# A change to a kernel

A Trainium2 kernel in raw Bass. Each change is traced through the code before it is run; then its result is given, and at the end why.

## The inputs

From the reference program:

~~~python
D_MODEL = 1024
BATCH = 1
SEQ = 256
DEPTH = 1
DEC_BATCH = 8
DEC_SEQ = 1
PAST_LEN = 2048
PAGE_SIZE = 128
MLA_HEADS = 8
Q_LORA = 256
KV_LORA = 128
QK_NOPE = 128
QK_ROPE = 64
V_HEAD = 128
ROPE_THETA = 10000.0
ATTN_SCALE = (QK_NOPE + QK_ROPE) ** -0.5
Q_BLOCK = 128
GLA_HEADS = 4
GLA_DK = 128
GLA_DV = 256
GLA_RANK = 16
GLA_TAU = 16.0
GLA_CHUNK = 64
N_MEM = 256
MEM_HEADS = 4
MEM_HEAD_DIM = 128
N_EXPERTS = 32
TOP_K = 4
D_FF = 1024
SWIGLU_LIMIT = 7.0
SWIGLU_ALPHA = 1.702
EPS = 1e-6
MLA_V_WIDTH = MLA_HEADS * V_HEAD
GLA_K_WIDTH = GLA_HEADS * GLA_DK
GLA_V_WIDTH = GLA_HEADS * GLA_DV
MEM_WIDTH = MEM_HEADS * MEM_HEAD_DIM
IN_SPLITS = (Q_LORA, KV_LORA, QK_ROPE, GLA_K_WIDTH, GLA_K_WIDTH, GLA_V_WIDTH, GLA_V_WIDTH, GLA_RANK, D_MODEL, D_MODEL)
D_IN = Q_LORA + KV_LORA + QK_ROPE + 2 * GLA_K_WIDTH + 2 * GLA_V_WIDTH + GLA_RANK + 2 * D_MODEL
kernel_name = "hybrid_mla_gla_moe_decode_step"
~~~

The reference program's inputs, by name, type and shape:

~~~text
x_prompt: float32 [1, 256, 1024]
x_sample: float32 [8, 1, 1024]
cache_kv_latent: float32 [1, 160, 128, 128]
cache_k_rope: float32 [1, 160, 128, 64]
state_gla: float32 [1, 8, 4, 128, 256]
cache_mem_k: float32 [1, 8, 256, 4, 128]
cache_mem_v: float32 [1, 8, 256, 4, 128]
page_table: int32 [8, 16]
mem_prompt: float32 [1, 256, 1024]
g_attn: float32 [1, 1024]
w_in: float32 [1, 1024, 5584]
g_q: float32 [1, 256]
g_kv: float32 [1, 128]
w_uq: float32 [1, 256, 1536]
w_uk: float32 [1, 128, 8, 128]
w_uv: float32 [1, 128, 8, 128]
w_a2: float32 [1, 16, 512]
b_a: float32 [1, 512]
g_gla: float32 [1, 256]
w_o_mla: float32 [1, 1024, 1024]
w_o_gla: float32 [1, 1024, 1024]
w_out: float32 [1, 1024, 1024]
g_mem: float32 [1, 1024]
w_mk: float32 [1, 1024, 512]
w_mv: float32 [1, 1024, 512]
g_cross: float32 [1, 1024]
w_mq: float32 [1, 1024, 512]
w_mo: float32 [1, 512, 1024]
g_ffn: float32 [1, 1024]
w_router: float32 [1, 1024, 32]
b_router: float32 [1, 32]
w_gate_up: float32 [1, 32, 1024, 2048]
b_gate_up: float32 [1, 32, 2048]
w_down: float32 [1, 32, 1024, 1024]
b_down: float32 [1, 32, 1024]
g_final: float32 [1024]
~~~

## The kernel

This version passes the check below. Parts that the changes do not touch are left out, as marked.

~~~python
from contextlib import ExitStack
import numpy as np
import concourse.bass as bass
from concourse import mybir
ALU = mybir.AluOpType
ACT = mybir.ActivationFunctionType
F32 = mybir.dt.float32
I32 = mybir.dt.int32
U32 = mybir.dt.uint32
AX = mybir.AxisListType.X
P = 128
D = 1024
KC = D // P
PROMPT, SAMPLE = 256, 8
T = PROMPT + SAMPLE
TILES = [(0, 128), (128, 128), (256, 8)]
H_MLA, NOPE, ROPE, LORA = 8, 128, 64, 128
H_GLA, DK, DV, CH = 4, 128, 256, 64
NCH = PROMPT // CH
H_MEM, NMEM = 4, 256
NE, TOPK, DFF = 32, 4, 1024
CAP = 64
SEATS = CAP - SAMPLE
# ... lines 24 to 26 left out
ATTN_SCALE = float((NOPE + ROPE) ** -0.5)
MEM_SCALE = float(P ** -0.5)
# ... lines 29 to 34 left out
GAINS = {"g_attn": 0, "g_mem": 8, "g_cross": 16, "g_ffn": 24, "g_final": 32, "g_q": 40, "g_kv": 42, "g_gla": 43, "b_a": 45}
N_GAINS = 49
CONSTS = {}
for _name, _n in [("ident", 128), ("ones", 128), ("count", 64), ("seat", 1), ("before", 128), ("rot", 128), ("cos", T), ("sin", T),
                  ("carry", PROMPT), ("causal", 384), ("upto", 64), ("spread", 128),
                  ("within", 2), ("pick", 8 * 32)]:
    CONSTS[_name] = (sum(n for _, n in CONSTS.values()), _n)
N_CONST = sum(n for _, n in CONSTS.values())
# ... lines 43 to 48 left out
def constants():
# ... lines 50 to 65 left out
    pos = np.concatenate([np.arange(PROMPT), np.full(SAMPLE, PAST)]).astype(f)
# ... lines 67 to 70 left out
    put("count", np.tile(np.concatenate([np.arange(SEATS), OWN_SEAT + np.arange(SAMPLE)]).astype(f), (P, 1)))
# ... lines 72 to 98 left out
LI = {n: i for i, n in enumerate(LIN)}
NORM_CHUNKS = {3: 2, 4: 1, 1: 1}
BY_CHUNK = ()
TURN = (["gains0", "gains1", "uk0", "uk1"] + [f"m{c}" for c in range(8)]
# ... lines 103 to 105 left out
        + [f"xk{b}_{g}" for b in range(8) for g in range(2)] + ["xp0", "xp1", "xst", "xp2", "xp3"]
        + ["cwt"])
TI = {n: i for i, n in enumerate(TURN)}
RING = [("in_a", "kr"), ("uq", "qr3"), ("mk", "mk3"), ("mv", "mv1"), ("gv0", "gv3"), ("gq", "gq3"), ("gk", "gk3"), ("gv1", "gv7"),
        ("uv", "uv7"), ("gg0", "gg3"), ("gg1", "gg7"), ("zm0", "zm3"), ("zm1", "zm7"), ("zg0", "zg3"), ("zg1", "zg7"),
        ("om0", "om3"), ("om1", "om7"), ("og0", "og3"), ("og1", "og7"), ("wo0", "wo3"), ("wo1", "wo7"), ("mq", "mq3"), ("mo", "mo7")]
RI = {n: i for i, (n, _) in enumerate(RING)}
# ... lines 113 to 120 stand in the diff
def build(nc, ins, outs, consts, gains):
    (x_prompt, x_sample, cache_lat, cache_rope, state_gla, mem_k_in, mem_v_in, page_table, mem_prompt, w_in,
     w_uq, w_uk, w_uv, w_a2, w_o_mla, w_o_gla, w_out, w_mk, w_mv, w_mq, w_mo,
     w_router, b_router, w_gate_up, b_gate_up, w_down, b_down) = ins
    (y_prompt, y_sample, o_lat_p, o_rope_p, o_state_p, o_memk_p, o_memv_p, o_lat_s, o_rope_s, o_state_s) = outs
    ctx = ExitStack()
    with ctx:
        sems = {}
        def S(name):
            if name not in sems:
                sems[name] = ctx.enter_context(nc.semaphore("s_" + name))
            return sems[name]
        def sb(name, n, dt=F32, p=P):
            return ctx.enter_context(nc.sbuf_tensor(name, [p, n], dt))
        B = [ctx.enter_context(nc.psum_tensor(f"bank{i}", [P, 512], F32)) for i in range(8)]
        TURN_BANKS, SCORE_BANK = [B[5], B[6]], B[7]
        SCORE_BANKS = [B[7], B[4]]
# ... lines 138 to 150 left out
        def slot(n):
            if n < RING_SLOTS:
                return ring[:, n * SLOT:(n + 1) * SLOT]
            o = {6: MOE_END, 7: 0, 8: MOE_END + SLOT, 9: MOE_END + 2 * SLOT}[n]
            return A[:, o:o + SLOT]
        def view(o, n, b=None):
            v = A[:, o:o + n]
            return v if b is None else v.rearrange("p (a b) -> p a b", b=b)
        X = ring[:, 4 * SLOT:6 * SLOT]
        def xview(o, n, b=None):
            v = X[:, o:o + n]
            return v if b is None else v.rearrange("p (a b) -> p a b", b=b)
# ... lines 163 to 174 left out
        rstd = small(T, T)
        past_max = small(4, 2)
        past_bias, past_sum, past_own, past_inv = (small(2) for _ in range(4))
# ... lines 178 to 183 left out
        def both_halves(keys, at, j, rows, c, block):
            v = keys[j][rows, 32 * c:32 * c + 32]
            return bass.AP(v.tensor, v.offset, [list(v.ap[0]), [at[j + 4] - at[j], 2], [block, 8], [1, 32]])
# ... lines 187 to 193 left out
        past = slot(3).rearrange("p (g n) -> p g n", g=2)
        q_blocks = past[:, 1, :].rearrange("p (g n) -> p g n", g=2)[:, :, 0:768].rearrange("p g (c j k) -> p g c j k", c=6, j=4)
        PAST_BANKS = [B[4], B[5], B[6], B[7]]
# ... lines 197 to 200 left out
        def lin_bank(name):
            return B[LI[name] % 4]
        def turn_bank(name):
            return B[7] if name == "cwt" else TURN_BANKS[TI[name] % 2]
# ... lines 205 to 217 left out
        def w_ready(eng, name):
            n = RI[name]
            eng.wait_ge(S(f"slot{RING_SLOT[n]}_loaded"), 16 * (len(before_in_slot(n)) + 1))
        x_tok = xview(0, 3072, D)
        m_tok = xview(3072, 2048, D)
# ... lines 223 to 225 left out
        X_BANK = [B[i] for i in (0, 1, 2, 3, 7, 4, 5, 6)]
# ... lines 227 to 235 left out
        QUERY_BLOCKS = [(1, slice(0, 256)), (0, slice(256, 384))]
# ... lines 237 to 245 left out
        v_tok = xview(0, 2048, D)
# ... lines 247 to 249 left out
        k_rows = slot(3)[0:64, 0:2048].rearrange("p (b n) -> p b n", b=SAMPLE)
        def row_parts(name):
# ... lines 252 to 254 left out
            if name == "ks":
                return [(ks_tok[32 * g:32 * g + SAMPLE, :], SAMPLE, (256 * g, 256 * g + 256)) for g in range(2)]
# ... lines 257 to 260 left out
            return [(vs_tok[32 * g:32 * g + SAMPLE, :], SAMPLE, (0, 512))]
        o_tok = view(12608, 2048, D)
# ... lines 263 to 276 left out
        hn_tok = view(4160, 3072, D)
# ... lines 278 to 284 left out
        hT = moe_buf(512, P)
        sel = moe_buf(3 * 2 * CAP, 2 * CAP)
        wsel = moe_buf(3 * 2 * CAP, 2 * CAP)
        pick_b = moe_buf(2 * CAP, CAP)
# ... lines 289 to 297 left out
        y_rows = moe_buf(1024)
# ... lines 299 to 303 left out
        weights = gate[:, 108:204].rearrange("p (t e) -> p t e", e=NE)
        top8 = up[:, 108:132].rearrange("p (t k) -> p t k", k=8)
        top_sum = up[:, 132:138]
        y_tok = view(4160, 3072, D)
        g_rows, y_junk, y_mean = slot(8)[:, 0:D], slot(9)[:, 0:3072].rearrange("p (i n) -> p i n", n=512), slot(8)[:, D:D + 16]
        Y_BANK = [[B[0], B[1]], [B[2], B[5]], [B[6], B[7]]]
        ROWS = [(tt, g) for g in range(2) for tt in range(3)]
        def row_bank(i):
            return B[5 + i % 3]
        def hn_part(i):
            tt, g = ROWS[i]
            n = TILES[tt][1]
# ... lines 316 to 320 left out
        def _(sp):
            def into(n, nk, cols):
                return slot(n)[:, 0:nk * cols].rearrange("p (c n) -> p c n", c=nk)
# ... lines 324 to 328 left out
            for half in range(2):
                for name, w, at in (("gv", w_in, C_GV), ("gg", w_in, C_GG), ("zm", w_in, C_ZM), ("zg", w_in, C_ZG),
                                    ("om", w_o_mla, 0), ("og", w_o_gla, 0), ("wo", w_out, 0)):
                    trunk[f"{name}{half}"] = (w_cols(w, at + 512 * half, 512), 8, 512)
            sp.dma_start(C[:], consts[:, 0:KEPT]).then_inc(S("units_loaded"), 16)
            sp.dma_start(gain_rows[0:N_GAINS, :], gains).then_inc(S("gains_loaded"), 16)
            for tt, (t0, n) in enumerate(TILES):
                src = x_prompt[0, t0:t0 + n, :] if tt < 2 else x_sample[:, 0, :]
                sp.dma_start(x_tok[0:n, tt, :], src).then_inc(S("x_loaded"), 16)
            for n, (name, _) in enumerate(RING):
                if name == "zm0":
                    sp.wait_ge(S("kv_sample"), 8)
                elif before_in_slot(n):
                    lin_full(sp, RING[before_in_slot(n)[-1]][1])
                src, nk, cols = trunk[name]
                sp.dma_start(into(RING_SLOT[n], nk, cols), src).then_inc(S(f"slot{RING_SLOT[n]}_loaded"), 16)
                if name == "in_a":
                    sp.dma_start(m_tok, mem_prompt[0].rearrange("(t p) d -> p t d", p=P)).then_inc(S("mem_loaded"), 16)
                    sp.dma_start(table, consts[:, KEPT:]).then_inc(S("const_loaded"), 16)
                    sp.dma_start(wuk, w_uk[0].rearrange("r h n -> r (h n)")).then_inc(S("uk_loaded"), 16)
            def load_expert(n, rows, used=None):
                if used is not None:
                    sp.wait_ge(S(f"slot{n}_used"), used)
                sp.dma_start(slot(n).rearrange("p (c n) -> p c n", n=rows.shape[-1]), rows).then_inc(S(f"slot{n}_loaded"), 16)
# ... lines 353 to 356 left out
            def down_of(e, h):
                if isinstance(e, int):
                    return w_down[0, e].rearrange("(h p c) n -> p h c n", p=P, h=2)[:, h]
                return w_down[0, bass.ds(e, 1)].rearrange("o (h p c) n -> p (o h) c n", p=P, h=2)[:, h]
            def load_gate_up(e, odd, used, first=0, last=4):
                for j in range(first, last):
                    load_expert(GATE_UP_SLOT[j][odd], gate_up_of(e, j), used)
            def load_down(e, used):
                for h in range(2):
                    load_expert(DOWN_SLOT[h], down_of(e, h), used)
            def loads_of_pass(p):
                load_gate_up(2, 0, p * (NE // 2 + 1) + 1)
                load_gate_up(3, 1, p * (NE // 2) + 1)
                load_down(1, p * N_DOWN + 1)
                with sp.Fori(1, NE // 4) as q:
                    load_gate_up(2 * q + 2, 0, p * (NE // 2 + 1) + q + 1, 0, 3)
                    load_down(2 * q, p * N_DOWN + 2 * q)
                    load_gate_up(2 * q + 2, 0, p * (NE // 2 + 1) + q + 1, 3, 4)
# ... lines 375 to 388 stand in the diff
            lin_full(sp, last_reader[1])
            load_expert(1, gate_up_of(0, 1))
            lin_full(sp, last_reader[2])
            load_expert(2, gate_up_of(0, 2))
            lin_full(sp, "xs")
            load_expert(6, gate_up_of(0, 3))
            lin_full(sp, "xpv1")
            load_expert(4, gate_up_of(1, 0))
            load_expert(5, gate_up_of(1, 1))
            lin_full(sp, last_reader[0])
            load_expert(0, gate_up_of(1, 2))
            sp.wait_ge(S("square_sums"), 5)
            sp.wait_ge(S("stored"), 16 * 7)
            load_expert(7, gate_up_of(1, 3))
            lin_full(sp, "lg")
            sp.wait_ge(S("rows_turned"), 6)
            for h in range(2):
                load_expert(DOWN_SLOT[h], down_of(0, h))
            loads_of_pass(0)
            sp.wait_ge(S("npass"), 1)
            npass = sp.value_load(whole[0:1, 0:1], min_val=1, max_val=MAX_PASS)
            with sp.If(npass > 1):
                with sp.Fori(1, npass) as p:
                    load_gate_up(0, 0, p * (NE // 2 + 1))
                    load_gate_up(1, 1, p * (NE // 2))
                    load_down(0, p * N_DOWN)
                    loads_of_pass(p)
            sp.wait_ge(S(f"slot{DOWN_SLOT[0]}_used"), npass * N_DOWN)
            r = GAINS["g_final"]
# ... lines 418 to 424 stand in the diff
        def _(pool):
            pool.dma_start(pages[0:16, 0:8].bitcast(I32), page_table.rearrange("b j -> j b"), allow_slow_non_contiguous=True)\
                .then_inc(S("pages_loaded"), 16)
            pool.wait_ge(S("x_loaded"), 48)
# ... lines 429 to 445 left out
            for n in range(16):
# ... lines 447 to 449 left out
                if n == 7:
                    turned(pool, "ckvt")
                    turned(pool, "krt")
                    for tt, (t0, m) in enumerate(TILES):
# ... lines 454 to 491 left out
            pool.wait_ge(S("y_rows"), 4)
            pool.dma_start(y_rows[0:32, :], b_down[0]).then_inc(S("b_down"), 16)
# ... lines 494 to 499 left out
        def _(pe):
# ... lines 501 to 506 left out
            def lin(name, parts, width, m=P):
                open_bank(name)
                for j, (l, r) in enumerate(parts):
                    mm = nc.tensor.matmul(lin_bank(name)[0:m, 0:width], l, r, start=(j == 0), stop=(j == len(parts) - 1))
                mm.then_inc(S("product_full"), 1)
            def turn(name, parts):
# ... lines 513 to 517 left out
                for at, src in parts:
                    k, m = src.shape[0], src.shape[-1]
                    r = src.base_partition()
                    mm = nc.tensor.transpose(turn_bank(name)[0:m, at:at + k], src, ident[r:r + k, r:r + k])
                mm.then_inc(S("turn_full"), 1)
            def norm(k, src, nchunk, width, groups=1):
                pe.wait_ge(S("squares"), squares_before(k) + 1)
                for g in range(groups):
                    for c in range(nchunk):
                        mm = nc.tensor.matmul(B[4 + g][:, 0:width], ones, src[:, (g * nchunk + c) * width:(g * nchunk + c + 1) * width],
                                              start=(c == 0), stop=(c == nchunk - 1))
                mm.then_inc(S("square_sums"), 1)
            def norm_chunk(k, c, width=T):
                pe.wait_ge(S("squares"), squares_before(k) + c + 1)
                mm = nc.tensor.matmul(B[4][:, 0:width], ones, squares[:, c * width:(c + 1) * width], start=(c == 0), stop=(c == KC - 1))
                if c == KC - 1:
                    mm.then_inc(S("square_sums"), 1)
            def w(name, nk, cols):
                return slot(RING_SLOT[RI[name]])[:, 0:nk * cols].rearrange("p (c n) -> p c n", c=nk)
            def project(names, ring_name, nk, cols, rhs, width=T, m=P, first=0):
                w_ready(pe, ring_name)
                for j, name in enumerate(names):
# ... lines 540 to 550 left out
            for c in range(KC):
                if c >= 6:
                    turned(pe, f"gains{c - 6}")
                for tt, (t0, n) in enumerate(TILES):
# ... lines 555 to 571 left out
            pe.wait_ge(S("rstd"), 1)
# ... lines 573 to 647 left out
            def early(*numbers):
                for n in numbers:
                    if n < len(EARLY):
                        group, at = [("gv0", 0), ("gq", 4), ("gk", 8), ("gv1", 12)][n // 4]
# ... lines 652 to 696 left out
            def pair_scores(k):
# ... lines 698 to 705 left out
                for qb, cols in QUERY_BLOCKS:
                    for odd in range(2):
                        half = slice(ROPE * odd, ROPE * odd + ROPE)
# ... lines 709 to 819 left out
            for tt in range(2):
                for pair in range(2):
                    name = f"go{2 * tt + pair}"
                    open_bank(name)
                    for h in (2 * pair, 2 * pair + 1):
                        at = DV * (h % 2)
# ... lines 826 to 851 left out
            for c in range(KC):
                project([f"wo{c}"], f"wo{c // 4}", 8, 512, mla_out, first=128 * (c % 4))
                pe.wait_ge(S(f"memory{c}"), 16)
                for g in range(2):
                    turn(f"xk{c}_{g}", [(NMEM * i + P * t, Kx[:, c, t, P * (2 * g + i):P * (2 * g + i) + P]) for i in range(2) for t in range(2)])
# ... lines 857 to 939 left out
            def turn_row_tile(i):
                tt, g = ROWS[i]
                t0, n = TILES[tt]
# ... lines 943 to 947 left out
            def keep_clock(n):
                for _ in range(n):
                    nc.tensor.transpose(B[3][:, 0:P], ident, ident)
# ... lines 951 to 956 left out
            for tt, (t0, n) in enumerate(TILES):
                mm = nc.tensor.matmul(B[4][0:n, tt:tt + 1], squares[:, t0:t0 + n], ones[:, 0:1], start=True, stop=True)
# ... lines 959 to 961 left out
            for tt, (t0, n) in enumerate(TILES):
# ... lines 963 to 971 left out
            nc.tensor.matmul(ranks[:, 0:2 * NE], con("before"), take_wide[:, NE:3 * NE], start=False, stop=False)
            nc.tensor.matmul(ranks[:, 2 * NE:3 * NE], ones, take[:, 0, :], start=False, stop=True).then_inc(S("product_full"), 1)
            lin_done(pe, "lt2")
            def gather(half, tiles=2):
                for k in range(4):
                    a = P * (k + 4 * half)
                    for tt, (_, n) in enumerate(TILES[:tiles]):
                        mm = nc.tensor.matmul(B[2 + 3 * half][:, P * k:P * k + P], hn_tok[0:n, tt, a:a + P], sel[0:n, tt, :], start=(tt == 0), stop=(tt == tiles - 1))
                mm.then_inc(S("gathered"), 1)
            def trunk_loads(n):
                return RING_SLOT.count(n)
            def gate_up_rows(first, last, e, p, q):
                for k in range(first, last):
                    n = GATE_UP_SLOT[k // 2][e]
                    if k % 2 == 0:
                        pe.wait_ge(S(f"slot{n}_loaded"), 16 * (p * (NE // 2 + 1 - e) + q + 1 + trunk_loads(n)))
                    for i in range(4):
                        a = 2 * DFF * (k % 2) + 512 * i
                        mm = nc.tensor.matmul(B[i // 2][CAP * (i % 2):CAP * (i % 2) + CAP, :], xg[:, k, CAP * e:CAP * e + CAP],
                                              slot(n)[:, a:a + 512], start=False, stop=(k == KC - 1))
                    if k % 2:
                        mm.then_inc(S(f"slot{n}_used"), 1)
            def bias_rows(e):
                for q in range(4):
                    nc.tensor.matmul(B[q // 2][CAP * (q % 2):CAP * (q % 2) + CAP, :], pick_b[32 * q:32 * q + 32, e, :], b_gu[32 * q:32 * q + 32, :],
                                     start=True, stop=False)
            def turn_hidden(n):
                pe.wait_ge(S("hidden"), n + 1)
# ... lines 1000 to 1019 stand in the diff
                for c in range(first, last):
                    if c >= 3:
                        pe.wait_ge(S("added"), 8 * m + c - 2)
                    nc.tensor.matmul(B[5 + c % 3][:, 0:T], y_rows[:, 128 * c:128 * c + 128], wselT, start=True, stop=True)\
# ... lines 1024 to 1027 left out
            def expert_pair(q, p, first, last=False):
# ... lines 1029 to 1035 left out
                gate_up_rows(0, 4, 0, p, q)
                if not first:
                    turn_hidden(n - 1)
                gate_up_rows(4, KC, 0, p, q)
                if first and isinstance(m, int):
                    pe.wait_ge(S("routed"), 1)
                    turn("cwt", [(t0, cw[0:n, tt, 0:32]) for tt, (t0, n) in enumerate(TILES)])
                if not first:
                    down_rows(n - 1, p, 2 * q - 1)
                banks_clipped(n + 1)
                bias_rows(1)
                gate_up_rows(0, 4, 1, p, q)
                turn_hidden(n)
# ... lines 1049 to 1055 stand in the diff
                    gather(0)
                pe.wait_ge(S("added"), 8 * m + 8)
                if not last:
                    gather(1)
                pe.wait_ge(S("weighted"), m + 1)
# ... lines 1061 to 1067 stand in the diff
            bias_rows(0)
            keep_clock(3)
            pe.wait_ge(S("rows_copied"), 6)
            lin_done(pe, "rk")
            pe.wait_ge(S("selected"), 1)
            gather(0, 3)
            gather(1, 3)
            def rows_of_residual(p):
                banks_clipped(p * NE + NE)
                pe.wait_ge(S("weights_copied"), p * (NE // 2) + (NE // 2 + 1))
                for c in range(KC):
                    for tt, (t0, n) in enumerate(TILES):
                        a = P * (c % 4)
                        nc.tensor.matmul(Y_BANK[tt][c // 4][0:n, a:a + P], h_T[:, c, t0:t0 + n], ident, start=(c % 4 == 0), stop=False,
                                         is_transpose=True)
            def add_to_rows(done):
                for tt, (t0, n) in enumerate(TILES):
                    for g in range(2):
                        mm = nc.tensor.matmul(Y_BANK[tt][g][0:n, :], wselT[:, t0:t0 + n], y_rows[:, 512 * g:512 * g + 512], start=False, stop=True)
                        if done:
                            mm.then_inc(S(done), 1)
            def experts(p):
                expert_pair(0, p, True)
                with pe.Fori(1, NE // 2 - 1) as q:
                    expert_pair(q, p, False)
# ... lines 1093 to 1099 stand in the diff
                with pe.Fori(1, npass) as p:
                    pe.wait_ge(S("y_rows"), p * (2 * NE) + 4)
                    pe.wait_ge(S("weights_copied"), p * (NE // 2) + 1)
                    add_to_rows(None)
                    pe.wait_ge(S("selected"), p * (NE // 2) + 1)
# ... lines 1105 to 1108 left out
            pe.wait_ge(S("y_rows"), npass * (2 * NE) + 4)
            pe.wait_ge(S("weights_copied"), npass * (NE // 2) + 1)
            add_to_rows("sum_rows")
            assert order == [len(LIN), len(TURN)]
        @block.scalar
        def _(act):
# ... lines 1115 to 1120 left out
            def out(name, dst, func=ACT.Copy, m=P, width=T, src=None, **kw):
# ... lines 1122 to 1124 left out
                nc.scalar.activation(dst, lin_bank(name)[0:m, 0:width] if src is None else src, func, **kw).then_inc(S("product_out"), 1)
            def gain(c, n, name):
                act.wait_ge(S("resid_added"), KC * n + c + 1)
                nc.scalar.activation(n_T[:, c, :], h_T[:, c, :], ACT.Copy, scale=gT[:, GAINS[name] + c:GAINS[name] + c + 1]).then_inc(S("gained"), 1)
# ... lines 1129 to 1134 left out
            def root(k, dst):
                act.wait_ge(S("inverse"), k)
                nc.scalar.activation(dst, dst, ACT.Sqrt).then_inc(S("rstd"), 1)
            turn_out("gains1", [(gT[:, 32:N_GAINS], P, (0, N_GAINS - 32))])
            turned(act, "gains0")
            for c in range(KC):
                act.wait_ge(S("x_turned"), c + 1)
                nc.scalar.activation(n_T[:, c, :], X_BANK[c][:, 0:T], ACT.Copy, scale=gT[:, GAINS["g_attn"] + c:GAINS["g_attn"] + c + 1])\
                    .then_inc(S("x_gained"), 1)
            def square_rows(i, src, n):
                nc.scalar.activation(square_junk[i][0:n, :], src, ACT.Square, scale=float(D ** -0.5), accum_out=row_sums[0:n, i:i + 1])\
                    .then_inc(S("token_sums"), 1)
            def root_of_rows(k, parts):
                act.wait_ge(S("inverse"), k)
                for cols, n in parts:
                    ins = nc.scalar.activation(row_sums[0:n, cols], row_sums[0:n, cols], ACT.Sqrt)
                ins.then_inc(S("rstd"), 1)
            act.wait_ge(S("x_loaded"), 48)
            for tt, (_, n) in enumerate(TILES):
                square_rows(tt, x_tok[0:n, tt, :], n)
            root_of_rows(1, [(slice(0, 2), P), (slice(2, 3), SAMPLE)])
# ... lines 1156 to 1158 left out
            root_of_rows(2, [(slice(3, 5), P)])
            turn_out("uk1", [(ukT[:, 512:1024], P, (0, 512))])
            for c in range(1, KC, 2):
                act.wait_ge(S("turn_full"), TI[f"m{c}"] + 1)
                nc.scalar.activation(memT[:, c, :], turn_bank(f"m{c}")[:, 0:NMEM], ACT.Copy, scale=gT[:, GAINS["g_mem"] + c:GAINS["g_mem"] + c + 1])\
# ... lines 1164 to 1166 left out
            root(3, rstd)
            out("mk0", memk[:, 0, :], width=NMEM)
            for h in range(H_MLA):
                out(f"qn{h}", big2[:, h, :])
                if h == 5:
                    root(4, rstd)
# ... lines 1173 to 1186 left out
            def past_exp(g):
                act.wait_ge(S("past_bias"), g + 1)
                nc.scalar.activation(past_own[:, g:g + 1], past_max[:, g, 1:2], ACT.Exp, bias=past_bias[:, g:g + 1], scale=ATTN_SCALE)
                nc.scalar.activation(past[:, g, :], past[:, g, :], ACT.Exp, bias=past_bias[:, g:g + 1], scale=ATTN_SCALE,
                                     accum_out=past_sum[:, g:g + 1]).then_inc(S("past_exp"), 1)
            def probs_out(g):
                for c in range(4):
                    if TI[f"P{g}_{c}"] % 2:
                        turn_out(f"P{g}_{c}", [(past[:, g, 512 * c:512 * c + 512], P, (0, 512))])
# ... lines 1196 to 1207 left out
            def early(*numbers):
                for n in numbers:
                    if n < len(EARLY):
                        group, c = EARLY[n][:2], int(EARLY[n][2])
                        dst = {"gv": gvT, "gq": gqT, "gk": gkT}[group]
                        out(EARLY[n], dst[:, c, :], scale=float(DK ** -0.5) if group == "gq" else 1.0)
# ... lines 1214 to 1221 left out
            def decay_step(u):
# ... lines 1223 to 1225 left out
                if u == 1:
                    link(nc.scalar.activation(gb, gb, ACT.Exp, scale=-1.0))
                if u == 2:
                    nc.scalar.activation(gb, gb, ACT.Ln, bias=1.0).then_inc(S("softplus"), 1)
                if u == 6:
                    act.wait_ge(S("cumulated"), 4)
                    nc.scalar.activation(ge[:, :, 0:PROMPT], gb[:, :, 0:PROMPT], ACT.Exp, scale=1.0 / 16)
                if u == 7:
                    nc.scalar.activation(ge[:, :, PROMPT:T], gla[:, :, PROMPT:T], ACT.Exp, scale=1.0 / 16).then_inc(S("decays"), 1)
                if u == 8:
                    act.wait_ge(S("to_chunk_end"), 4)
                    nc.scalar.activation(gtmp[:, :, 0:PROMPT], gtmp[:, :, 0:PROMPT], ACT.Exp, scale=1.0 / 16)
                if u == 9:
                    nc.scalar.activation(gb[:, :, 0:PROMPT], gb[:, :, 0:PROMPT], ACT.Exp, scale=-1.0 / 16).then_inc(S("k_factors"), 1)
# ... lines 1240 to 1243 left out
            def unit_exp(h):
                act.wait_ge(S("shifted"), h + 1)
                for qb, cols in QUERY_BLOCKS:
                    u = 2 * h + qb
                    ins = nc.scalar.activation(att[h % 2][:, cols], att[h % 2][:, cols], ACT.Exp, bias=nmx[:, u:u + 1],
                                               accum_out=nmx[:, 16 + u:17 + u])
# ... lines 1250 to 1279 left out
            nc.scalar.activation(gla_junk[:, 0:DV], SCORE_BANK[:, 0:DV], ACT.Square, accum_out=gla_sum[:, 8:9]).then_inc(S("o_sample_squared"), 1)
# ... lines 1281 to 1287 left out
            nc.scalar.activation(o_smp, SCORE_BANK[:, 0:DV], ACT.Copy, scale=gla_scale[:, 8:9]).then_inc(S("o_sample"), 1)
            for n in range(8):
                h, odd = n // 2, n % 2
                if n == 6:
                    out("gg6", silu_gg[:, 6, :], ACT.Silu)
                if odd == 0:
                    act.wait_ge(S(f"state_out{h}"), 32)
                out(f"kv{n}", states[:, h, odd:4:2, :], src=lin_bank(f"kv{n}")[:].rearrange("p (c v) -> p c v", c=2))
# ... lines 1296 to 1299 left out
            for n in range(4):
                tt, pair = n // 2, n % 2
                lin_full(act, f"go{n}")
                for j in range(2):
                    i = 2 * n + j
                    nc.scalar.activation(gla_junk[:, DV * i:DV * i + DV], lin_bank(f"go{n}")[:, DV * j:DV * j + DV], ACT.Square,
                                         accum_out=gla_sum[:, i:i + 1]).then_inc(S("gla_squared"), 1)
# ... lines 1307 to 1309 left out
            for c in range(KC):
                out(f"zm{c}", sig_zm[:, c, :], ACT.Sigmoid)
                if c == 3:
                    for h in range(H_GLA):
                        if TI[f"gt{h}"] % 2:
                            act.wait_ge(S("turn_full"), TI[f"gt{h}"] + 1)
                            for j in range(2):
                                ins = nc.scalar.activation(gla_out[:, 2 * h + j, 0:PROMPT], turn_bank(f"gt{h}")[:, DV * j:DV * j + DV], ACT.Copy,
                                                           scale=gT[:, GAINS["g_gla"] + j:GAINS["g_gla"] + j + 1])
# ... lines 1319 to 1326 left out
            for c in range(KC):
# ... lines 1328 to 1330 left out
                for g in range(2):
                    if TI[f"xk{c}_{g}"] % 2:
                        turn_out(f"xk{c}_{g}", [(KxT[c].rearrange("p a b -> p (a b)")[:, 512 * g:512 * g + 512], P, (0, 512))])
# ... lines 1334 to 1337 left out
            def memory_exp(h):
                act.wait_ge(S("x_shifted"), h + 1)
                for qb in range(2):
                    ins = nc.scalar.activation(xatt[h % 2][:, qb, :], SCORE_BANKS[h % 2][:, NMEM * qb:NMEM * qb + NMEM], ACT.Exp,
                                               bias=xshift[:, 2 * h + qb:2 * h + qb + 1], accum_out=xsum[:, 2 * h + qb:2 * h + qb + 1])
# ... lines 1343 to 1351 left out
            out("xs", xs, ACT.Exp, width=NMEM, bias=xshift[:, 8:9], accum_out=xsum[:, 8:9])
# ... lines 1353 to 1361 left out
            for g in range(2):
                out(f"xpv{g}", xov[g], width=512, scale=xinv[:, 8:9])
# ... lines 1364 to 1369 left out
            def row_tile_out(i):
# ... lines 1371 to 1373 left out
                nc.scalar.activation(dst, src, ACT.Copy, scale=rstd_tok[0:TILES[tt][1], tt:tt + 1]).then_inc(S("rows_copied"), 1)
# ... lines 1375 to 1381 left out
            nc.scalar.activation(rstd_tok[0:SAMPLE, 2:3], rstd_tok[0:SAMPLE, 2:3], ACT.Sqrt).then_inc(S("rstd"), 1)
            act.wait_ge(S("rstd"), 6)
# ... lines 1384 to 1387 left out
            nc.scalar.activation(weights, weights, ACT.Exp).then_inc(S("top_exp"), 1)
# ... lines 1389 to 1391 left out
            def gathered(g):
                places = CAP if isinstance(g, int) and g == 0 else SEATS
                for half in range(2):
                    act.wait_ge(S("gathered"), 2 * g + half + 1)
                    nc.scalar.copy(xg[:, 4 * half:4 * half + 4, :].rearrange("p k (e c) -> p k e c", e=2)[:, :, :, 0:places],
                                   B[2 + 3 * half][:].rearrange("p (k e c) -> p k e c", k=4, e=2)[:, :, :, 0:places]).then_inc(S("x_pair"), 1)
            def hidden_out(n):
                act.wait_ge(S("hidden_turned"), n + 1)
                nc.scalar.copy(hT.rearrange("p a b -> p (a b)"), B[3][:]).then_inc(S("hT"), 1)
            def sigmoid(n):
                act.wait_ge(S("gate"), n + 1)
# ... lines 1403 to 1409 stand in the diff
                    nc.scalar.copy(y_rows[CAP * odd:CAP * odd + CAP, 512 * half:512 * half + 512], B[4][CAP * half:CAP * half + CAP, :])\
                        .then_inc(S("y_rows"), 1)
            def expert_pair(q, p, first, last=False):
                m = p * (NE // 2) + q
                n = 2 * m
# ... lines 1415 to 1421 left out
                if not last:
                    gathered(m + 1)
                act.wait_ge(S("weights_turned"), m + 1)
                nc.scalar.copy(wselT, B[6][:, 0:T]).then_inc(S("weights_copied"), 1)
                down_out(p, 2 * q, 0)
            def experts(p):
                gathered(p * (NE // 2))
                expert_pair(0, p, True)
                with act.Fori(1, NE // 2 - 1) as q:
# ... lines 1431 to 1434 left out
            experts(0)
            act.wait_ge(S("npass"), 1)
            npass = act.value_load(whole[0:1, 0:1], min_val=1, max_val=MAX_PASS)
            with act.If(npass > 1):
# ... lines 1439 to 1453 stand in the diff
            V = nc.vector
            steps = [0]
            def link(ins):
                steps[0] += 1
# ... lines 1458 to 1469 left out
            def scale_by_rms(k, src, dst, gain, nchunk, width, dim, rs, groups=1):
                dve.wait_ge(S("square_sums"), k - 1)
                for g in range(groups):
                    ins = V.tensor_scalar(rs[:, g, 0:width], B[4 + g][:, 0:width], 1.0 / dim, EPS, ALU.mult, ALU.add)
                link(ins)
                V.reciprocal(rs[:, :, 0:width], rs[:, :, 0:width]).then_inc(S("inverse"), 1)
                dve.wait_ge(S("rstd"), k)
# ... lines 1477 to 1483 left out
            def inverse_of_squares(k, dim, rs):
                dve.wait_ge(S("square_sums"), k - 1)
                link(V.tensor_scalar(rs, B[4][:, 0:T], 1.0 / dim, EPS, ALU.mult, ALU.add))
                V.reciprocal(rs, rs).then_inc(S("inverse"), 1)
                dve.wait_ge(S("rstd"), k)
# ... lines 1489 to 1514 left out
            inverse_of_rows_at_start(3, [(slice(0, 2), P), (slice(2, 3), SAMPLE)])
            dve.wait_ge(S("square_sums"), 1)
            link(V.tensor_copy(rstd2[:, 0, :], B[4][:, 0:T]))
# ... lines 1518 to 1522 left out
            inverse_of_rows_at_start(5, [(slice(3, 5), P)])
            dve.wait_ge(S("rstd"), 2)
# ... lines 1525 to 1536 left out
            scale_by_rms(3, cq, cq, "g_q", 2, T, 256, rstd)
# ... lines 1538 to 1542 left out
            scale_by_rms(4, ckvT[:, None, :], ckvT[:, None, :], "g_kv", 1, T, LORA, rstd)
# ... lines 1544 to 1566 left out
            for odd in range(2):
                half = slice(64 * odd, 64 * odd + 64)
                V.tensor_tensor(own_rope[half, :, odd:8:2], q_pairs[half, :, PROMPT:T].rearrange("p j b -> p b j"),
                                bc(krT[half, PROMPT:T, None], [64, 8, 4]), ALU.mult).then_inc(S("q_sample"), 1)
            lin_done(dve, "mk1")
            lin_full(dve, "qb")
            for g in range(2):
                V.tensor_copy(q_blocks[:, g, 0:4, :, 0:8], lin_bank("qb")[:, 0:256].rearrange("p (c h b) -> p c b h", c=4, b=8)[:, :, 4 * g:4 * g + 4, :])
                for odd in range(2):
                    ins = V.tensor_copy(q_blocks[:, g, 4:6, :, odd:8:2],
                                        lin_bank("qb")[:, 256 + 64 * odd:320 + 64 * odd].rearrange("p (c j b) -> p c b j", c=2, b=8)[:, :, 4 * g:4 * g + 4, :])
# ... lines 1578 to 1587 left out
            def probs_out(g):
                for c in range(4):
                    if TI[f"P{g}_{c}"] % 2 == 0:
                        turn_out(f"P{g}_{c}", [(past[:, g, 512 * c:512 * c + 512], P, (0, 512))])
# ... lines 1592 to 1773 left out
            def keys_turned(c):
                for g in range(2):
                    if TI[f"xk{c}_{g}"] % 2 == 0:
                        turn_out(f"xk{c}_{g}", [(flat(KxT[c])[:, 512 * g:512 * g + 512], P, (0, 512))])
            add_to_residual(evacuated("wo", big2), keys_turned)
            V.memset(xq_wide, 0.0).then_inc(S("x_wide"), 1)
            inverse_of_squares(5, D, rstd2[:, 0, :])
# ... lines 1781 to 1826 left out
            V.memset(y_rows, 0.0).then_inc(S("y_rows"), 4)
# ... lines 1828 to 1835 left out
            V.tensor_scalar(rstd_tok[:, 0:2], B[4][:, 0:2], 1.0 / D, EPS, ALU.mult, ALU.add)
            link(V.tensor_scalar(rstd_tok[0:SAMPLE, 2:3], B[4][0:SAMPLE, 2:3], 1.0 / D, EPS, ALU.mult, ALU.add))
            V.reciprocal(rstd_tok[:, 0:2], rstd_tok[:, 0:2])
            V.reciprocal(rstd_tok[0:SAMPLE, 2:3], rstd_tok[0:SAMPLE, 2:3]).then_inc(S("inverse"), 1)
            dve.wait_ge(S("rstd"), 6)
            for tt, (_, n) in enumerate(TILES):
# ... lines 1842 to 1848 left out
            for tt, (_, n) in enumerate(TILES):
# ... lines 1850 to 1853 left out
            V.tensor_tensor(weights, logits[:, :, PADS:], bc(top8[:, :, 0:1], [P, 3, NE]), ALU.subtract).then_inc(S("top_shifted"), 1)
            by_place = [P, 3, 2, CAP]
            def one_hots(ranks):
                V.tensor_tensor(sel.rearrange("p t (e c) -> p t e c", e=2), bc(con("count")[:, None, None, 0:CAP], by_place),
# ... lines 1858 to 1861 left out
            def pick_bias(eye):
                V.tensor_copy(pick_b, bc(eye.rearrange("p (e o) -> p e o", o=1), [P, 2, CAP])).then_inc(S("bias_picked"), 1)
# ... lines 1864 to 1871 left out
            link(V.tensor_tensor(weights, weights, take, ALU.mult))
            link(V.tensor_reduce(top_sum[:, 0:3], weights, AX, ALU.add))
            link(V.tensor_scalar(top_sum[:, 0:3], top_sum[:, 0:3], 0.5, None, ALU.max))
            link(V.reciprocal(top_sum[:, 3:6], top_sum[:, 0:3]))
            V.tensor_tensor(cw[:, :, 0:NE], weights, bc(top_sum[:, 3:6, None], [P, 3, NE]), ALU.mult).then_inc(S("routed"), 1)
# ... lines 1877 to 1881 left out
            link(V.tensor_scalar(cnts[0:1, 33:34], cnts[0:1, 32:33], float(SEATS), 1.0, ALU.is_gt, ALU.add))
            for j in range(2, MAX_PASS):
                link(V.scalar_tensor_tensor(out=cnts[0:1, 32 + j:33 + j], in0=cnts[0:1, 32:33], scalar=float(SEATS * j), in1=cnts[0:1, 31 + j:32 + j],
                                            op0=ALU.is_gt, op1=ALU.add))
            V.tensor_copy(whole[0:1, 0:1], cnts[0:1, 31 + MAX_PASS:32 + MAX_PASS]).then_inc(S("npass"), 1)
            def add_scattered(m, first, last):
                for c in range(first, last):
                    dve.wait_ge(S("scattered"), 8 * m + c + 1)
                    V.tensor_tensor(h_T[:, c, :], h_T[:, c, :], B[5 + c % 3][:, 0:T], ALU.add).then_inc(S("added"), 1)
            def hidden(n, p, q, odd):
                dve.wait_ge(S(f"slot{GATE_UP_SLOT[3][odd]}_used"), p * (NE // 2 + 1 - odd) + q + 1)
                V.tensor_scalar(gate, B[0][:], 7.0, None, ALU.min).then_inc(S("gate"), 1)
                V.tensor_scalar(up, B[1][:], 7.0, -7.0, ALU.min, ALU.max).then_inc(S("up_clipped"), 1)
# ... lines 1895 to 1900 left out
            def expert_pair(q, p, first, last=False):
# ... lines 1902 to 1911 left out
                if not last:
# ... lines 1913 to 1916 left out
                add_scattered(m, 0, KC)
                hidden(2 * m + 1, p, q, 1)
                pick_bias(cureye[:, 2:4])
            def experts(p):
                expert_pair(0, p, True)
# ... lines 1922 to 1928 stand in the diff
            npass = dve.value_load(whole[0:1, 0:1], min_val=1, max_val=MAX_PASS)
            with dve.If(npass > 1):
                with dve.Fori(1, npass) as p:
                    V.tensor_scalar(posm, posm, float(-SEATS), None, ALU.add).then_inc(S("next_ranks"), 1)
                    dve.wait_ge(S("next_ranks"), p)
                    dve.wait_ge(S("gathered"), p * NE)
                    one_hots(posm[:, :, 0:2])
                    pick_bias(eyes[:, 0:2])
                    experts(p)
            def inverse_of_rows(tt, n):
                dve.wait_ge(S("sum_squared"), 2 * tt + 2)
                m = y_mean[0:n, 6 + tt:7 + tt]
                link(V.scalar_tensor_tensor(out=m, in0=y_mean[0:n, 2 * tt:2 * tt + 1], scalar=EPS, in1=y_mean[0:n, 2 * tt + 1:2 * tt + 2],
                                            op0=ALU.add, op1=ALU.add))
                V.reciprocal(m, m).then_inc(S("inverse"), 1)
            def rows_of_result(tt, n):
                dve.wait_ge(S("rstd"), 7 + tt)
                for g in range(2):
                    a = slice(512 * g, 512 * g + 512)
                    ins = V.scalar_tensor_tensor(out=y_tok[0:n, tt, a], in0=Y_BANK[tt][g][0:n, :], scalar=y_mean[0:n, 6 + tt:7 + tt],
# ... lines 1949 to 1959 stand in the diff
_OUTS = [(1, 256, 1024), (8, 1, 1024), (1, 1, 256, 128), (1, 1, 256, 64), (1, 1, 4, 128, 256), (1, 1, 256, 4, 128), (1, 1, 256, 4, 128),
         (1, 8, 1, 128), (1, 8, 1, 64), (1, 8, 4, 128, 256)]
def kernel(**inputs):
    import concourse.bacc as _bacc
    from concourse.bass_utils import run_bass_kernel_spmd as _run
# ... lines 1965 to 1976 left out
    outs = [nc.dram_tensor(f"out_{i}", shape, F32, kind="ExternalOutput").ap() for i, shape in enumerate(_OUTS)]
# ... lines 1978 to 1980 left out
~~~

## The check

Each version is built for the chip and then run in the instruction-level simulator with its race detector on. The run must end, and the outputs must be finite and agree with the reference within bounds. A version can fail by a data race, a semaphore race, a deadlock, NaN or inf, wrong values, a read of memory that it has not written, or a refusal by the build. The simulator fills memory that was never written with NaN and refuses most reads of bytes that still belong to an earlier tile.

## Change 1, to the kernel above

~~~diff
--- before.py
+++ after.py
@@ -113,8 +113,8 @@
 RING_SLOT = [0, 3, 1, 2, 0, 1, 2, 0, 1, 2, 0, 3, 1, 2, 0, 3, 1, 2, 0, 3, 1, 2, 0]
 GATE_UP_SLOT = ((3, 4), (1, 5), (2, 0), (6, 7))
 DOWN_SLOT = (8, 9)
-LAST_DOWN_SLOT = ((3, 1), (2, 6))
-N_DOWN = NE - 2
+LAST_DOWN_SLOT = (3, 1, 2, 6)
+N_DOWN = NE - 1
 PADS, LOW = 8 - TOPK, -3.0e38
 def before_in_slot(n):
     return [i for i in range(n) if RING_SLOT[i] == RING_SLOT[n]]
@@ -375,14 +375,23 @@
                     load_gate_up(2 * q + 3, 1, p * (NE // 2) + q + 1, 0, 3)
                     load_down(2 * q + 1, p * N_DOWN + 2 * q + 1)
                     load_gate_up(2 * q + 3, 1, p * (NE // 2) + q + 1, 3, 4)
-                with sp.Fori(NE // 4, NE // 2 - 1) as q:
+                with sp.Fori(NE // 4, NE // 2 - 2) as q:
                     load_down(2 * q, p * N_DOWN + 2 * q)
                     load_gate_up(2 * q + 2, 0, p * (NE // 2 + 1) + q + 1)
                     load_down(2 * q + 1, p * N_DOWN + 2 * q + 1)
                     load_gate_up(2 * q + 3, 1, p * (NE // 2) + q + 1)
-                for e in (NE - 2, NE - 1):
-                    for h in range(2):
-                        load_expert(LAST_DOWN_SLOT[e % 2][h], down_of(e, h), p * (NE // 2 + 1) + NE // 2)
+                q = NE // 2 - 2
+                load_down(2 * q, p * N_DOWN + 2 * q)
+                load_gate_up(2 * q + 2, 0, p * (NE // 2 + 1) + q + 1)
+                load_down(2 * q + 1, p * N_DOWN + 2 * q + 1)
+                load_gate_up(2 * q + 3, 1, p * (NE // 2) + q + 1, 0, 3)
+                load_expert(DOWN_SLOT[0], down_of(NE - 2, 0), p * N_DOWN + NE - 2)
+                load_gate_up(2 * q + 3, 1, p * (NE // 2) + q + 1, 3, 4)
+                load_expert(DOWN_SLOT[1], down_of(NE - 2, 1), p * N_DOWN + NE - 2)
+                for i, n in enumerate(LAST_DOWN_SLOT):
+                    sp.wait_ge(S(f"slot{n}_used"), p * (NE // 2 + 1) + NE // 2)
+                    sp.dma_start(slot(n)[:, 0:2 * D].rearrange("p (c n) -> p c n", n=D), down_of(NE - 1, i // 2)[:, 2 * (i % 2):2 * (i % 2) + 2, :])\
+                        .then_inc(S(f"slot{n}_loaded"), 16)
             last_reader = {RING_SLOT[n]: reader for n, (_, reader) in enumerate(RING)}
             lin_full(sp, last_reader[3])
             load_expert(3, gate_up_of(0, 0))
@@ -418,7 +427,10 @@
             sp.dma_start(g_rows, gains[r:r + KC, :].rearrange("(o c) p -> o (c p)", o=1).to_broadcast([P, D])).then_inc(S("g_rows"), 16)
             for tt, (t0, n) in enumerate(TILES):
                 dst = y_prompt[0, t0:t0 + n, :] if tt < 2 else y_sample[:, 0, :]
-                sp.wait_ge(S("y_rows_out"), tt + 1)
+                if tt < 2:
+                    sp.wait_ge(S("y_rows_out"), tt + 1)
+                else:
+                    sp.wait_ge(S("rstd"), 10)
                 sp.dma_start(dst, y_tok[0:n, tt, :]).then_inc(S("y_stored"), 16)
             sp.wait_ge(S("y_stored"), 48)
         @block.gpsimd
@@ -1000,20 +1012,31 @@
                 for i in range(4):
                     mm = nc.tensor.transpose(B[3][:, 128 * i:128 * i + 128], up.rearrange("p (a c) -> p c a", c=4)[:, i, :], ident)
                 mm.then_inc(S("hidden_turned"), 1)
-            def down_rows(n, p, e, at=None):
+            def down_product(k, weights):
+                for half in range(2):
+                    mm = nc.tensor.matmul(B[4][CAP * half:CAP * half + CAP, :], hT[:, k % 4, CAP * (k // 4):CAP * (k // 4) + CAP],
+                                          weights[:, 512 * half:512 * half + 512], start=(k == 0), stop=(k == KC - 1))
+                return mm
+            def down_half(h, n, p, e):
+                if h == 0:
+                    pe.wait_ge(S("hT"), n + 1)
+                    pe.wait_ge(S("y_rows"), 2 * n + 4)
+                j = DOWN_SLOT[h]
+                pe.wait_ge(S(f"slot{j}_loaded"), 16 * (p * N_DOWN + e + 1))
+                for c in range(4):
+                    mm = down_product(4 * h + c, slot(j)[:, D * c:D * c + D])
+                mm.then_inc(S(f"slot{j}_used"), 1)
+            def down_rows(n, p, e):
+                down_half(0, n, p, e)
+                down_half(1, n, p, e)
+            def last_down_rows(n, p):
                 pe.wait_ge(S("hT"), n + 1)
                 pe.wait_ge(S("y_rows"), 2 * n + 4)
-                for k in range(KC):
-                    h, c = k // 4, k % 4
-                    j = DOWN_SLOT[h] if at is None else at[h]
-                    if c == 0:
-                        pe.wait_ge(S(f"slot{j}_loaded"), 16 * (p * N_DOWN + e + 1 if at is None else (p + 1) * (NE // 2 + 1) + trunk_loads(j)))
-                    for half in range(2):
-                        a = D * c + 512 * half
-                        mm = nc.tensor.matmul(B[4][CAP * half:CAP * half + CAP, :], hT[:, c, CAP * (k // 4):CAP * (k // 4) + CAP],
-                                              slot(j)[:, a:a + 512], start=(k == 0), stop=(k == KC - 1))
-                    if c == 3:
-                        mm.then_inc(S(f"slot{j}_used"), 1)
+                for i, j in enumerate(LAST_DOWN_SLOT):
+                    pe.wait_ge(S(f"slot{j}_loaded"), 16 * ((p + 1) * (NE // 2 + 1) + trunk_loads(j)))
+                    for c in range(2):
+                        mm = down_product(2 * i + c, slot(j)[:, D * c:D * c + D])
+                    mm.then_inc(S(f"slot{j}_used"), 1)
             def scatter(m, first, last):
                 pe.wait_ge(S("y_rows"), 4 * m + 4)
                 pe.wait_ge(S("weights_copied"), m + 1)
@@ -1049,7 +1072,7 @@
                 if first:
                     turned(pe, "cwt")
                 scatter(m, 0, 5)
-                gate_up_rows(4, KC, 1, p, q)
+                gate_up_rows(4, 6 if last else KC, 1, p, q)
                 scatter(m, 5, KC)
                 if not last:
                     pe.wait_ge(S("selected"), m + 2)
@@ -1061,7 +1084,10 @@
                 for tt, (t0, k) in enumerate(TILES):
                     mm = nc.tensor.transpose(B[6][:, t0:t0 + k], wsel[0:k, tt, :], ident[0:k, 0:k])
                 mm.then_inc(S("weights_turned"), 1)
-                down_rows(n, p, 2 * q, LAST_DOWN_SLOT[0] if last else None)
+                down_half(0, n, p, 2 * q)
+                if last:
+                    gate_up_rows(6, KC, 1, p, q)
+                down_half(1, n, p, 2 * q)
             pe.wait_ge(S("b_gate_up"), 64)
             pe.wait_ge(S("b_down"), 16)
             pe.wait_ge(S("bias_picked"), 1)
@@ -1093,7 +1119,7 @@
                 expert_pair(NE // 2 - 1, p, False, True)
                 turn_hidden(p * NE + (NE - 1))
                 rows_of_residual(p)
-                down_rows(p * NE + (NE - 1), p, NE - 1, LAST_DOWN_SLOT[1])
+                last_down_rows(p * NE + (NE - 1), p)
             experts(0)
             npass = pe.value_load(whole[0:1, 0:1], min_val=1, max_val=MAX_PASS)
             with pe.If(npass > 1):
@@ -1403,7 +1429,7 @@
                 nc.scalar.activation(sg, gate, ACT.Sigmoid, scale=1.702).then_inc(S("sigmoid"), 1)
             def down_out(p, e, odd):
                 if isinstance(e, int) and e >= N_DOWN:
-                    act.wait_ge(S(f"slot{LAST_DOWN_SLOT[odd][1]}_used"), (p + 1) * (NE // 2 + 1))
+                    act.wait_ge(S(f"slot{LAST_DOWN_SLOT[-1]}_used"), (p + 1) * (NE // 2 + 1))
                 else:
                     act.wait_ge(S(f"slot{DOWN_SLOT[1]}_used"), p * N_DOWN + e + 1)
                 for half in range(1 if isinstance(e, int) and e == NE - 1 else 2):
@@ -1439,15 +1465,26 @@
                 with act.Fori(1, npass) as p:
                     experts(p)
             nc.scalar.activation(y_mean[:, 15:16], rstd_tok[:, 0:1], ACT.Sqrt)
-            for tt, (_, n) in enumerate(TILES):
-                for g in range(2):
-                    i = 2 * tt + g
-                    act.wait_ge(S("sum_rows"), i + 1)
-                    nc.scalar.activation(y_junk[0:n, i, :], Y_BANK[tt][g][0:n, :], ACT.Square, scale=float(D ** -0.5),
-                                         accum_out=y_mean[0:n, i:i + 1]).then_inc(S("sum_squared"), 1)
-            for tt, (_, n) in enumerate(TILES):
+            def squares_of_rows(tt, g):
+                i, n = 2 * tt + g, TILES[tt][1]
+                act.wait_ge(S("sum_rows"), i + 1)
+                nc.scalar.activation(y_junk[0:n, i, :], Y_BANK[tt][g][0:n, :], ACT.Square, scale=float(D ** -0.5),
+                                     accum_out=y_mean[0:n, i:i + 1]).then_inc(S("sum_squared"), 1)
+            def root_of_rows(tt):
+                n = TILES[tt][1]
                 act.wait_ge(S("inverse"), 7 + tt)
                 nc.scalar.activation(y_mean[0:n, 6 + tt:7 + tt], y_mean[0:n, 6 + tt:7 + tt], ACT.Sqrt).then_inc(S("rstd"), 1)
+            squares_of_rows(0, 0)
+            squares_of_rows(0, 1)
+            squares_of_rows(1, 0)
+            root_of_rows(0)
+            squares_of_rows(1, 1)
+            squares_of_rows(2, 0)
+            squares_of_rows(2, 1)
+            root_of_rows(1)
+            root_of_rows(2)
+            act.wait_ge(S("rstd"), 9)
+            nc.scalar.activation(y_tok[0:SAMPLE, 2, :], y_tok[0:SAMPLE, 2, :], ACT.Copy, scale=y_mean[0:SAMPLE, 8:9]).then_inc(S("rstd"), 1)
             assert order[0] == len(LIN)
         @block.vector
         def _(dve):
@@ -1922,7 +1959,7 @@
                 with dve.Fori(1, NE // 2 - 1) as q:
                     expert_pair(q, p, False)
                 expert_pair(NE // 2 - 1, p, False, True)
-                dve.wait_ge(S(f"slot{LAST_DOWN_SLOT[1][1]}_used"), (p + 1) * (NE // 2 + 1))
+                dve.wait_ge(S(f"slot{LAST_DOWN_SLOT[-1]}_used"), (p + 1) * (NE // 2 + 1))
                 V.tensor_copy(y_rows[CAP:2 * CAP, 512:1024], B[4][CAP:2 * CAP, :]).then_inc(S("y_rows"), 1)
             experts(0)
             dve.wait_ge(S("npass"), 1)
@@ -1949,11 +1986,15 @@
                                                  in1=g_rows[0:n, a], op0=ALU.mult, op1=ALU.mult)
                 ins.then_inc(S("y_rows_out"), 1)
             dve.wait_ge(S("g_rows"), 16)
-            for tt, (_, n) in enumerate(TILES):
-                inverse_of_rows(tt, n)
-                if tt:
-                    rows_of_result(tt - 1, TILES[tt - 1][1])
-            rows_of_result(2, SAMPLE)
+            inverse_of_rows(0, P)
+            rows_of_result(0, P)
+            inverse_of_rows(1, P)
+            for g in range(2):
+                a = slice(512 * g, 512 * g + 512)
+                dve.wait_ge(S("sum_rows"), 5 + g)
+                V.tensor_tensor(y_tok[0:SAMPLE, 2, a], Y_BANK[2][g][0:SAMPLE, :], g_rows[0:SAMPLE, a], ALU.mult)
+            inverse_of_rows(2, SAMPLE)
+            rows_of_result(1, P)
 _INS = ["x_prompt", "x_sample", "cache_kv_latent", "cache_k_rope", "state_gla", "cache_mem_k", "cache_mem_v", "page_table", "mem_prompt",
         "g_attn", "w_in", "g_q", "g_kv", "w_uq", "w_uk", "w_uv", "w_a2", "b_a", "g_gla", "w_o_mla", "w_o_gla", "w_out", "g_mem", "w_mk",
         "w_mv", "g_cross", "w_mq", "w_mo", "g_ffn", "w_router", "b_router", "w_gate_up", "b_gate_up", "w_down", "b_down", "g_final"]
~~~

### Trace

1. Hunks in order.
 - Constants: LAST_DOWN_SLOT becomes flat (3, 1, 2, 6); N_DOWN goes 30 to 31.
 - SP loads: the Fori ends at q=13; q=14 is unrolled; expert 30's down weights go to slots 8 and 9; expert 31's go as four 2-row pieces to slots 3, 1, 2, 6.
 - SP stores: the sample tile waits `rstd` 10 instead of `y_rows_out` 3.
 - PE: down_product, down_half, last_down_rows; the last pair's gate_up_rows is split at k=6 around down_half(0); B[4], hT, slots 7, 8, 9.
 - ACT: down_out's wait; final squares and roots reordered; a new in-place scale of y_tok[0:8, 2, :].
 - DVE: the last copy's wait; the tail writes y_tok[0:8, 2, :] early from Y_BANK[2].

2. Do the loads and uses of slots 8 and 9 agree? Per pass, the down loads are e=0, 1, then 2..15, 16..27 (q=8..13), 28, 29, and 30: 31 per slot. PE calls down_half for e=0..30: 31 uses. Expert e waits for e uses; expert 30 waits `p * N_DOWN + NE - 2` = 30. PE waits `16 * (p * N_DOWN + e + 1)` = 496 for e=30 at p=0. The g_rows load waits slot8_used at npass*31, the last read of slot 8. The counts agree.

3. Do slots 3, 1, 2, 6 agree? Each takes 16 gate-up loads and one piece of expert 31, so 17 per pass. The piece waits p*17+16 uses, which is expert 30's gate-up reads finished. PE waits 16*((p+1)*17 + trunk_loads(j)); slot 6 has no trunk load, giving 272 at p=0. Uses reach 17, as the next pass's `p * (NE // 2 + 1)` expects. Piece i holds half i//2 and chunks 2*(i%2), +1; PE's k=2i+c reads hT[:, k%4] with column half k//4. For i=3, k=6, 7: half 1, chunks 2, 3. The weights match, and 2*D columns fit the slot.

4. Can the last pair deadlock? SP issues down 29, then gate-up 31's slots 4, 5, 0 (15 uses each, from expert 29), then slot 8 for expert 30 after down 29, then slot 7, then slot 9. PE does gate-up 30, down 29, gate-up 31 k=0..5, scatter, down_half(0), k=6, 7, down_half(1). Every load waits for a use that stands earlier in PE's stream. DVE's hidden(31) waits slot7_used 16, raised before down_half(1), and PE waits for nothing from hidden(31) until turn_hidden(31). No cycle appears.

5. Does the interleaving damage B[4] or hT? Between the halves PE writes only B[0] and B[1], so B[4]'s has_written bits are untouched. down_half(0) starts at k=0 with start, half 1 ends at k=7. hT is overwritten only after turn_hidden(31), which follows down_half(1) on PE, and matmuls complete in program order by the Trainium skill on TensorE. ACT's down_out(30) now takes the else branch (30 < 31) and waits slot9_used 31, raised by down_half(1). Expert 31's copies wait slot6_used 17, raised by the last piece. Closed.

6. Do the tail's semaphores progress? `rstd` stands at 6. ACT squares (0,0), (0,1), (1,0); DVE inverse_of_rows(0) waits sum_squared 2 and raises inverse to 7; ACT's root gives rstd 7. DVE rows_of_result(0) then runs. inverse_of_rows(1) waits sum_squared 4. inverse_of_rows(2) waits 6, and ACT reaches all six squares before root_of_rows(1). Then inverse 8 and 9, rstd 8 and 9, ACT's scale at rstd 9 and rstd 10 for SP. DVE's rows_of_result(1) waits rstd 8. No cycle. The name root_of_rows is redefined after its earlier printed calls, so those still use the first body.

7. Who orders y_tok[0:8, 2, :]? DVE writes it unscaled, then inverse_of_rows(2) raises inverse 9 on the same in-order datapath; ACT reads after inverse 9. ACT's scale uses y_mean[0:8, 8:9], written by its own Sqrt and waited through rstd 9. The value is row * g * rstd, equal to the old product within rounding. SP's wait for 10 covers the store. g_rows was waited for at the start of the DVE tail.

8. Who orders the reads of the sample banks? Y_BANK[2] is [B[6], B[7]]. ACT's squares_of_rows(2, 0) runs
 `act.wait_ge(S("sum_rows"), i + 1)` with i=4, so 5, and reads B[6][0:8, :]. DVE's new loop runs
 `dve.wait_ge(S("sum_rows"), 5 + g)`, again 5 for g=0, and
 `V.tensor_tensor(y_tok[0:SAMPLE, 2, a], Y_BANK[2][g][0:SAMPLE, :], ...)`, reading B[6][0:8, :]. For g=1 both wait for 6 and read B[7][0:8, :]. In the old order DVE's read sat in rows_of_result(2) behind rstd 9, which ACT raised only after all six squares.

9. Does any other wait separate them? Before the loop DVE has waited sum_squared 4, from inverse_of_rows(1); ACT's (2,0) square gives 5 and (2,1) gives 6. DVE waits for 6 only in inverse_of_rows(2), after its two reads. ACT waits for nothing from DVE between squares (1,1) and (2,1). So nothing orders the pairs in either direction.

10. Would they meet in time? Once sum_squared reaches 4, ACT goes straight to the 512-column square of B[6]. DVE runs a one-column add and a one-column reciprocal, then its own 512-column read of B[6]. ACT's instruction lasts about 186 + 0.833*512 ns or more, so DVE's read is likely to start inside it; the B[7] pair follows closely.

11. Is read against read harmless? Both touch quadrant 0 of one bank. The Trainium skill's PSUM page says any two of the engines on one bank and quadrant at once raise PSUM_COLLISION, ScalarE read with VectorE read included, and that colliding reads mostly return wrong data. The kernel's own last y_rows copy shares B[4] with ACT only through partitions 64..127 against 0..63, which are different quadrants. Here the quadrant is the same.

12. Weighing: load counts, slot reuse, last-pair order and the tail's semaphore chain all close. The open fault is the unordered ACT and DVE access to B[6] and B[7], partitions 0..7. It brings no hang, and the first thing to be reported should be a PSUM bank conflict. The remaining doubt is whether the detector charges two reads of one bank. The forecast is a data race of the bank-conflict kind.

Verdict before the run: it fails with a data race (chance of passing: 21 in 100).

### Result

The version failed with a data race.

~~~text
PsumBankConflict: PSUM bank conflict (core 0): DVE READ(bank6) and the earlier Activation READ(bank6) both use PSUM bank 6, partitions 0-31, and nothing orders them: the earlier instruction is Activation instruction #475 and engine DVE is only synchronized with Activation instructions through #474.
Prior Instruction I-5389 : ACT Activation wait:S[s_sum_rows]>=5 out=[dt.float32@arena_set+23592:[[25640, 8], [1, 512]], dt.float32@arena_set+18476:[[25640, 8], [1, 1]]] in=[dt.float32@bank6_set:[[512, 8], [1, 512]], 0, 0.03125, 0] func=ActivationFunctionType.Square  update:S[s_sum_squared]++1
Current Instruction I-6669 : DVE TensorTensor wait:S[s_sum_rows]>=5 out=[dt.float32@arena_set+6208:[[25640, 8], [1, 512]]] in=[dt.float32@bank6_set:[[512, 8], [1, 512]], dt.float32@arena_set+17448:[[25640, 8], [1, 512]]] op=AluOpType.mult 
~~~

## Trying a fix

Steps 8 and 9 found this. Activation I-5389 is the square of `Y_BANK[2][0]`; DVE I-6669 is the early `V.tensor_tensor`; both wait only `s_sum_rows` 5. One repair puts each DVE read, bank 7 too, behind ACT's square, which `sum_squared` 5 and 6 report.

~~~diff
--- before.py
+++ after.py
@@ -1992,5 +1992,5 @@
             for g in range(2):
                 a = slice(512 * g, 512 * g + 512)
-                dve.wait_ge(S("sum_rows"), 5 + g)
+                dve.wait_ge(S("sum_squared"), 5 + g)
                 V.tensor_tensor(y_tok[0:SAMPLE, 2, a], Y_BANK[2][g][0:SAMPLE, :], g_rows[0:SAMPLE, a], ALU.mult)
             inverse_of_rows(2, SAMPLE)
~~~

ACT raises `sum_squared` to 5 after its read of B[6] and to 6 after B[7], so each DVE read follows ACT's read of its bank. ACT itself waited for `sum_rows` 5 and 6, so PE's writes stay ordered too. ACT needs only inverse 7 before those squares, which DVE has raised by then, so no cycle arises. The remaining risk is a fault in the later in-place scale or the store, hidden so far; both chains appear closed. Chance of passing: 92 in 100.

The patched version passed the check.

The run confirms that waits for `sum_squared` 5 and 6 order both pairs of reads; the patched version was not run on a chip. It cures the fault and keeps the early product, the in-place scale and every other hunk. It gives up the overlap of the two engines' reads within one bank; DVE may still read B[6] while ACT reads B[7]. The bank 6 and bank 7 waits were not tested separately.

## Why change 1 failed

The rule is in the message and in the Trainium skill's PSUM page: a ScalarE read and a VectorE read of one bank and quadrant at once raise PSUM_COLLISION, with mostly wrong data. Before the change, DVE's reads stood in `rows_of_result(2, SAMPLE)` behind `rstd` 9, which ACT raised after all its squares. A chip would be harmed whenever the two reads overlap, and the failing version left that to timing.

The trace in hindsight. The forecast was right. Steps 8 and 9 decided it, and step 11 supplied the rule. The result settles the doubt left in step 12, "whether the detector charges two reads of one bank": it does. Step 10's overlap in time is weaker than stated. It starts both engines at sum_squared 4, but DVE's `rows_of_result(0, P)` stands between `rstd` 7 and that wait, while ACT goes on to its squares after raising `rstd` 7, so DVE may arrive later. The message asks only for an order and does not need the estimate.

To carry over. When a PSUM read is moved earlier on one engine, list every other engine's read of that bank and quadrant as well as the writes, and find the wait that orders each pair; a shared wait on the producing matmul orders neither reader against the other.
